# A change to a kernel

A Trainium2 kernel in raw Bass. Each change is traced through the code before it is run; then its result is given, and at the end why.

## The inputs

From the reference program:

~~~python
D_MODEL = 1024
BATCH = 1
SEQ = 256
DEPTH = 1
DEC_BATCH = 1
DEC_SEQ = 64
PAST_LEN = 128
CHUNK = 64
A_HEADS = 8
A_DK = 128
A_DV = 128
D_A = A_HEADS * A_DK
D_B = D_MODEL // 2
CONV_K = 31
N_EXPERTS = 16
N_GROUPS = 4
EXP_PER_GROUP = N_EXPERTS // N_GROUPS
TOP_K = 2
D_FF = D_MODEL
MASK_SCORE = -1.0e4
N_IN = 4 * D_A + 2 * D_B + 2 * D_MODEL
SPLITS = [D_A, 2 * D_A, 3 * D_A, 4 * D_A, 4 * D_A + D_B, 4 * D_A + 2 * D_B,
          4 * D_A + 2 * D_B + D_MODEL]
DN_ALPHA = (2 * DEPTH) ** 0.25
DN_BETA = (8 * DEPTH) ** -0.25
LN_EPS = 1e-5
kernel_name = "hgrn2_conformer_gated_moe_stream_step"
_drawn_inputs = setup_inputs
def setup_inputs(seed: int = 0) -> dict:
    key = jax.random.key(seed)
    ks = jax.random.split(key, 32)
    n = lambda i, s: jax.random.normal(ks[i], s, jnp.float32)
    return {
        "x_prompt": n(0, (BATCH, SEQ, D_MODEL)),
        "x_sample": n(1, (DEC_BATCH, DEC_SEQ, D_MODEL)),
        "state_hgrn": 0.3 * n(2, (DEPTH, DEC_BATCH, A_HEADS, A_DK, A_DV)),
        "state_conv": 0.5 * n(3, (DEPTH, DEC_BATCH, CONV_K - 1, D_B)),
        "ln_in_g": 1.0 + 0.05 * n(4, (D_MODEL,)),
        "ln_in_b": 0.05 * n(5, (D_MODEL,)),
        "w_in": n(6, (DEPTH, D_MODEL, N_IN)) * D_MODEL ** -0.5,
        "lb_logits": 0.5 * n(7, (DEPTH, D_A)),
        "hg_norm_g": 1.0 + 0.05 * n(8, (DEPTH, A_DV)),
        "w_o_a": n(9, (DEPTH, D_A, D_MODEL)) * (D_A ** -0.5 * DN_BETA),
        "conv_w": n(10, (DEPTH, CONV_K, D_B)) * CONV_K ** -0.5,
        "conv_b": 0.02 * n(11, (DEPTH, D_B)),
        "cn_g": 1.0 + 0.05 * n(12, (DEPTH, D_B)),
        "cn_b": 0.05 * n(13, (DEPTH, D_B)),
        "w_o_b": n(14, (DEPTH, D_B, D_MODEL)) * (D_B ** -0.5 * DN_BETA),
        "w_out": n(15, (DEPTH, D_MODEL, D_MODEL)) * (D_MODEL ** -0.5 * DN_BETA),
        "ln1_g": 1.0 + 0.05 * n(16, (DEPTH, D_MODEL)),
        "ln1_b": 0.05 * n(17, (DEPTH, D_MODEL)),
        "w_router": n(18, (D_MODEL, N_EXPERTS)) * D_MODEL ** -0.5,
        "router_bias": 0.01 * n(19, (N_EXPERTS,)),
        "w_gate_e": n(20, (DEPTH, N_EXPERTS, D_MODEL, D_FF)) * D_MODEL ** -0.5,
        "w_up_e": n(21, (DEPTH, N_EXPERTS, D_MODEL, D_FF)) * D_MODEL ** -0.5,
        "w_down_e": n(22, (DEPTH, N_EXPERTS, D_FF, D_MODEL)) * (D_FF ** -0.5 * DN_BETA),
        "ln2_g": 1.0 + 0.05 * n(23, (DEPTH, D_MODEL)),
        "ln2_b": 0.05 * n(24, (DEPTH, D_MODEL)),
    }
def setup_inputs(seed=0):
    import zlib
    import numpy as np
    out = dict(_drawn_inputs(seed))
    spreads = {}
    factors = {'state_hgrn': 6.875, 'hg_norm_g': 4.051, 'conv_b': 4.279, 'cn_g': 4.054, 'cn_b': 3.331}
    for name, (base, spread) in spreads.items():
        noise = np.random.default_rng([zlib.crc32(name.encode()), seed]).standard_normal(out[name].shape)
        drawn = base * np.exp(spread * noise) if base else spread * noise
        out[name] = __import__('jax').numpy.asarray(drawn.astype(out[name].dtype))
    for name, factor in factors.items():
        out[name] = (out[name] * factor).astype(out[name].dtype)
    return out
~~~

## The kernel

This version passes the check below. Parts that the changes do not touch are left out, as marked.

~~~python
from contextlib import ExitStack
import concourse.bass as bass
from concourse import mybir
F32 = mybir.dt.float32
F32R = mybir.dt.float32r
BF16 = mybir.dt.bfloat16
I32 = mybir.dt.int32
ALU = mybir.AluOpType
ACT = mybir.ActivationFunctionType
AX_X = mybir.AxisListType.X
P = 128
D = 1024
KT = D // P
SEQ, DEC = 256, 64
T = SEQ + DEC
HEADS = 8
DB = 512
CT = DB // P
TAPS = 31
HALO = TAPS - 1
UW = HALO + SEQ + HALO + DEC
CW = UW - HALO
# ... lines 23 to 29 left out
PARTS = 12
# ... lines 31 to 34 left out
TILES = [(0, 128), (128, 128), (256, 64)]
LV = [64, 32, 16, 8, 4, 2, 1]
BLK = 64
LW = 7 * BLK
LEVEL_BANKS = [4, 5, 2]
NG = 12
XO = [0] + [256 + i * T for i in range(6)]
# ... lines 42 to 47 stand in the diff
    c = np.zeros((P, CWID), np.float32)
    c[:, 0:P] = np.eye(P)
    c[:, COFF["reset"]:COFF["reset"] + T] = 1.0
    for t0, _ in TILES:
        c[:, COFF["reset"] + t0] = 0.0
    c[:, COFF["tri"]:COFF["tri"] + P] = np.triu(np.ones((P, P)), 1)
    c[:, COFF["i64"]:COFF["i64"] + CAP] = np.arange(CAP)
    c[:, COFF["i16"]:COFF["i16"] + NE] = np.arange(NE)
    c[:, COFF["i4"]:COFF["i4"] + GR] = np.arange(GR)
    s, t = np.arange(P)[:, None] % BLK, np.arange(BLK)[None, :]
# ... lines 58 to 64 stand in the diff
GATE_BANKS = [4, 6, 7, 3]
OA_BANKS = [0, 1, 2, 5]
OB_BANKS = [3, 4, 0, 1]
class Chain:
    def __init__(self, eng, sem, per=0):
        self.eng, self.sem, self.per, self.base, self.n = eng, sem, per, 0, 0
    def turn(self, i):
        self.base, self.n = (i * self.per if self.per else 0), 0
    def __call__(self, ins):
        self.n += 1
        ins.then_inc(self.sem, 1)
        self.eng.wait_ge(self.sem, self.base + self.n)
    def end(self):
        assert self.n == self.per, (self.n, self.per)
def signal(eng, ins, sem, value):
    ins.then_inc(sem, 1)
    eng.wait_ge(sem, value)
def build(nc, a, o):
    with ExitStack() as ctx:
        def sb(name, shape, dt=F32):
            return ctx.enter_context(nc.sbuf_tensor(name, shape, dt))
        def sem(name):
            return ctx.enter_context(nc.semaphore(name))
        with ExitStack() as early:
            x_at, w_at = 8 * D, 16 * D
            split_t, split_x, _, split_w = (early.enter_context(nc.sbuf_tensor(name, [P, n], F32R)) for name, n in (
                ("split_t", x_at), ("split_x", 2 * KT * T), ("split_gap", w_at - x_at - 2 * KT * T), ("split_w", 6 * D)))
        ring = sb("ring", [P, RING, 2, 4, D])
# ... lines 93 to 95 left out
        cst = sb("cst", [P, CWID])
        ones_t = sb("ones", [P, P])
        ones = ones_t[:, :]
        xT = sb("xT", [P, KT, T])
        mid = sb("mid", [P, KT * T + CT * CW + 4 * P])
# ... lines 101 to 108 stand in the diff
        utail = sb("utail", [P, CT, 2, HALO])
# ... lines 110 to 115 stand in the diff
        ar = sb("ar", [P, AR])
        ps = ctx.enter_context(nc.psum_tensor("ps", [P, 8, 512], F32))
        def carve(first, *sizes):
            out, at = [], first
            for n in sizes:
                out.append(ar[:, at:at + n])
                at += n
            assert at <= AR, at
            return out
        ident = cst[:, 0:P]
        reset = cst[:, COFF["reset"]:COFF["reset"] + T]
        tri = cst[:, COFF["tri"]:COFF["tri"] + P]
# ... lines 128 to 136 stand in the diff
        (hq, hk, hV, he, hw, hls, hb, heb, hqeb, hkde, hkT, hAM, hAS, hSA, hosq, hrs, hebl, _, hSst, hSo) = carve(
            0, 2 * T, 2 * T, 384, T, T, T, T, T, T, T, 384, 3 * LW, 384, P, T, T, 4, 892, 2 * P, 2 * P)
        two = lambda v: v.rearrange("p (b n) -> p b n", b=2)
# ... lines 140 to 142 left out
        mTf, sgbf, _, t12f, cnf, csq = carve(0, KT * T, KT * T, 2 * T, 2 * T, CT * T, CT * CW)
        gb1f, ncv = carve(7680, 2 * D, 2 * DB)
        crs = acc
        mT = mTf.rearrange("p (k n) -> p k n", k=KT)
        sgb = sgbf.rearrange("p (k n) -> p k n", k=KT)
        sgl = carve(2 * KT * T, KT * T)[0].rearrange("p (k n) -> p k n", k=KT)
        t12 = t12f.rearrange("p (b n) -> p b n", b=2)
        cn = cnf.rearrange("p (c n) -> p c n", c=CT)
        csq = csq.rearrange("p (c n) -> p c n", c=CT)
        ncv = ncv.rearrange("p (s n) -> p s n", s=2)
        gb1 = gb1f.rearrange("p (g n) -> p g n", g=2)
        x1 = mid[:, 0:3 * D].rearrange("p (t n) -> p t n", t=3)
        g2 = mid[:, 3 * D:4 * D]
        x1T = xT
        b2, yaccf, wrt, rb, L16, S16, Z16, M16, N16, O1, O2, GT16, PS6, G3, G4, rt, cur, cnt, cnti, eXT0, ehs, eh, ehT, eos, ePm, eGm, eGT = carve(
            0, D, 3 * D, KT * NE, NE, *[48] * 8, 72, 24, 24, 144, 18, 20, 4, KT * P, D, D, KT * P, D, 384, 384, 384)
        yacc = yaccf.rearrange("p (t n) -> p t n", t=3)
        eXT = [v.rearrange("p (k n) -> p k n", k=KT) for v in (eXT0, xT[:, :, :].rearrange("p k n -> p (k n)")[:, 0:KT * P])]
        ehT = ehT.rearrange("p (k n) -> p k n", k=KT)
        ePm, eGm, eGT = (v.rearrange("p (t n) -> p t n", t=3) for v in (ePm, eGm, eGT))
        wrt = wrt.rearrange("p (k n) -> p k n", k=KT)
        L16, S16, Z16, M16, N16, O1, O2, GT16 = (v.rearrange("p (t n) -> p t n", t=3) for v in (L16, S16, Z16, M16, N16, O1, O2, GT16))
        PS6 = PS6.rearrange("p (m s) -> p m s", s=6)
        G3 = G3.rearrange("p (t g) -> p t g", t=6)
        G4 = G4.rearrange("p (t g) -> p t g", t=6)
# ... lines 168 to 178 stand in the diff
            sem(n) for n in ("xh_ready", "xl_ready", "whi_ready", "wlo_ready", "uhi_ready", "ulo_ready", "thi_ready", "tlo_ready"))
        wg_in = [sem(f"wg_in{b}") for b in range(2)]
        wb_in = sem("wb_in")
        yb_done, mb_ready = sem("yb_done"), sem("mb_ready")
        wh_in = [sem(f"wh_in{b}") for b in range(2)]
        st_in = [sem(f"st_in{b}") for b in range(2)]
        names = ("f_done q_done v_done ls_ready w_ready k_ready b_ready dr_ready dl_ready E_ready q_sb ac_ready "
                 "kde_ready xr_ready xk_ready a_done am_ready as_ready qeb_ready kdec_ready kT_done kT_sb s_done sa_sb o_done "
                 "osq_ready rms_done rstd_ready rstd_exp o_out so_ready so_stored hc_dve hp_dve hc_act hp_act hc_pool hp_pool v_sb round")
        h = {n: sem(n) for n in names.split()}
        tailT_done, tail_stored = sem("tailT_done"), sem("tail_stored")
        cmean_done, cdiff_ready, csq_ready, cvar_done, crs_ready, cz_ready, cn_ready = (
            sem(n) for n in ("cmean_done", "cdiff_ready", "csq_ready", "cvar_done", "crs_ready", "cz_ready", "cn_ready"))
        wt_in = [sem(f"wt_in{j}") for j in range(4)]
        t_done, sgt_ready, og_ready, oa_done, m_ready = sem("t_done"), sem("sgt_ready"), sem("og_ready"), sem("oa_done"), sem("m_ready")
        wo_in = sem("wo_in")
        gb1_in, gb2_in, router_in = (sem(n) for n in ("gb1_in", "gb2_in", "router_in"))
        mix_done, var1, rstd1, x1_ready, x1T_done, x1T_sb = (sem(n) for n in ("mix_done", "var1", "rstd1", "x1_ready", "x1T_done", "x1T_sb"))
        yacc_ready = sem("yacc_ready")
        logit_done, lmax_ready, lexp_ready, chosen, pos_done, routed = (
            sem(n) for n in ("logit_done", "lmax_ready", "lexp_ready", "chosen", "pos_done", "routed"))
        group_in = [sem(f"group_in{g}") for g in range(SLOTS)]
        names = ("group_used pick_ready gpick_ready eXT_done eXT_a eXT_b eGT_done eGT_sb silu_ready eh_ready ehT_done ehT_a ehT_b "
                 "eos_ready y_done y_added pick_step gpick_step y_back")
        e = {n: sem(n) for n in names.split()}
        var2, rstd2, y_ready, y_stored = (sem(n) for n in ("var2", "rstd2", "y_ready", "y_stored"))
# ... lines 205 to 208 left out
        def flat(v):
            return v.rearrange("p k n -> p (k n)")
        su = ring[:, 3].rearrange("p b k n -> p (b k n)").rearrange("p (c s k n) -> p c s k n", c=CT, s=2, k=KT)
# ... lines 212 to 215 left out
        SLOT, PC = 8 * D, D
        xhF, xh = parts(split_x, 0, KT * T)
        _, xl = parts(split_x, KT * T, KT * T)
        whF, wh = parts(split_w, 0, 3 * PC)
        _, wl = parts(split_w, 3 * PC, 3 * PC)
        pieces = [[parts(split_t, (4 * bb + q) * PC, PC) for q in range(4)] for bb in range(2)]
        t_hi, t_lo = [z[0:2] for z in pieces], [z[2:4] for z in pieces]
        piece = lambda v, q: v[:, q * PC:q * PC + PC]
        u_hi = [[(piece(whF, q), piece(wh, q)) for q in range(2)], t_hi[0]]
        u_lo = [[(None, piece(wl, q)) for q in range(2)], t_lo[0]]
        xhk, xhkF, xlk = (v.rearrange("p (k n) -> p k n", k=KT) for v in (xh, xhF, xl))
        sh = slots[:, :, :].rearrange("p b (s k n) -> p b s k n", s=4, k=KT)
        stl = slots[:, :, 0:24 * P].rearrange("p b (k n) -> p b k n", n=P)
        so = ring[:, 2].rearrange("p b k n -> p (b k) n")
# ... lines 230 to 253 stand in the diff
                sp.dma_start(flat(su[:, c, 0]), cols(UA0, c)).then_inc(wu_in[c], 16)
                sp.dma_start(flat(su[:, c, 1]), cols(UB0, c)).then_inc(wu_in[c], 16)
            def load_head(i, b):
                c = 2 * i + b
                for s, first in ((0, F0), (1, Q0), (3, V0)):
                    sp.dma_start(flat(sh[:, b, s]), cols(first, c)).then_inc(wh_in[b], 16)
            def load_state(i, b):
                sp.dma_start(hSst[:, b, :], a["state_hgrn"][0, 0, bass.ds(2 * i + b, 1)].rearrange("o p n -> (o p) n")).then_inc(st_in[b], 16)
            def load_pair(b, tiles):
                for s, c in enumerate(tiles):
                    sp.dma_start(flat(stl[:, b, 8 * s:8 * s + 8]), column(w_in_c, c)).then_inc(wg_in[b], 16)
# ... lines 265 to 274 stand in the diff
                sp.dma_start(sob[k], w_ob_k[:, k]).then_inc(wb_in, 16)
            with sp.Fori(1, 4) as i:
                for b in range(2):
                    sp.wait_ge(h["v_done"], 2 * i + b - 1)
                    load_head(i, b)
# ... lines 280 to 298 left out
            sp.dma_start(flat(so), w_out_k).then_inc(wo_in, 16)
# ... lines 300 to 307 left out
            sp.dma_start(gb1[:, 0, :], bcast(a["ln1_g"][0], D)).then_inc(gb1_in, 16)
            sp.dma_start(gb1[:, 1, :], bcast(a["ln1_b"][0], D)).then_inc(gb1_in, 16)
            sp.wait_ge(cn_ready, 8)
            sp.dma_start(g2, bcast(a["ln2_g"][0], D)).then_inc(gb2_in, 16)
            experts = [a[n] for n in ("w_gate_e", "w_up_e", "w_down_e")]
            def load_group(i, g):
                src = experts[g % PARTS // 4]
                sp.dma_start(wslot[:, g % SLOTS, :], column(src, 4 * (2 * i + g // PARTS) + g % 4)).then_inc(group_in[g % SLOTS], 16)
# ... lines 316 to 325 left out
            sp.dma_start(rb, bcast(a["router_bias"], NE)).then_inc(router_in, 16)
# ... lines 327 to 329 left out
            sp.dma_start(b2, bcast(a["ln2_b"][0], D)).then_inc(gb2_in, 16)
# ... lines 331 to 347 left out
            for t, (t0, c) in enumerate(TILES):
                sp.wait_ge(y_ready, t + 1)
                dst = o["y_prompt"][0, t0:t0 + c] if t < 2 else o["y_sample"][0]
                sp.dma_start(dst, yacc[0:c, t, :]).then_inc(y_stored, 16)
            sp.wait_ge(y_stored, 48)
        @block.tensor
# ... lines 354 to 365 stand in the diff
                    pe.wait_ge(ready, t + 1)
                    for hf in range(2):
                        bank = banks[2 * t + hf]
                        if bank in banks[:2 * t + hf]:
                            pe.wait_ge(copied, banks.index(bank) + 1)
# ... lines 371 to 384 stand in the diff
                    pe.wait_ge(h["ls_ready"], 2 * i + b)
                project(0, piece(wh, 0), piece(wl, 0)).then_inc(h["f_done"], 1)
            def cur_q(i, b, first, after_rms):
                pe.wait_ge(wlo_ready, 2 * (2 * i + b) + 2)
# ... lines 389 to 392 left out
                project(1, piece(wh, 1), piece(wl, 1)).then_inc(h["q_done"], 1)
            def value_tile(b, t):
                t0, n = TILES[t]
                for k in range(KT):
# ... lines 397 to 403 stand in the diff
                value_tile(b, 1)
                value_tile(b, 2).then_inc(h["v_done"], 1)
            def levels(i, b, first):
# ... lines 407 to 412 left out
                for t, (t0, n) in enumerate(TILES):
                    bank = LEVEL_BANKS[t]
                    for lv in range(1, 8):
                        for m in range(n // BLK):
                            s0 = t0 + BLK * m
# ... lines 418 to 421 left out
                            last = mm(ps[BLK * m:BLK * m + BLK, bank, (lv - 1) * BLK:lv * BLK], lo, ro, True, True)
                    if t < 2:
                        last = mm(ps[0:BLK, bank, LW:LW + BLK], X[b][:, t0:t0 + BLK], X[b][:, t0 + BLK:t0 + 2 * BLK], True, True)
                    if t:
                        last.then_inc(h["a_done"], 1)
            def prev_kT(i, b, first):
# ... lines 428 to 430 left out
                for t, (t0, n) in enumerate(TILES):
                    last = pe.transpose(ps[0:n, 7, t * P:t * P + P], hkde[:, t0:t0 + n], ident)
                last.then_inc(h["kT_done"], 1)
            def prev_states(i, b):
# ... lines 435 to 437 left out
                for t, (t0, n) in enumerate(TILES):
                    last = mm(ps[:, 7, t * P:t * P + P], hkT[0:n, t, :], hV[0:n, t, :], True, True)
                last.then_inc(h["s_done"], 1)
            def prev_out(i, b, first):
# ... lines 442 to 449 left out
                mm(ps[:, 6, 0:128], hV[:, 0, :], hAS[:, 0, :], True, True)
                mm(ps[:, 6, 128:256], hSA, hqeb[:, 128:256], True, False)
                mm(ps[:, 6, 128:256], hV[:, 1, :], hAS[:, 1, :], False, True)
                mm(ps[:, 6, 256:320], hSst[:, b, :], hqeb[:, 256:320], True, False)
                pe.wait_ge(h["as_ready"], 2 * n1 + 2)
                mm(ps[:, 6, 256:320], hV[0:64, 2, :], hAS[0:64, 2, 0:64], False, True).then_inc(h["o_done"], 1)
            def rms(i, b):
                n1 = 2 * i + b
                pe.wait_ge(h["q_sb"], n1 + 2)
# ... lines 459 to 465 stand in the diff
                    rms(*pprev)
                if prev:
                    prev_kT(*prev, first_prev)
                    levels(*prev, first_prev)
                    prev_states(*prev)
                if pprev:
                    cur_q(*cur, False, True)
                cur_v(*cur, first)
# ... lines 474 to 501 left out
            mm(ps[:, 4, 0:T], ones, hosq, True, True).then_inc(h["rms_done"], 1)
# ... lines 503 to 577 left out
            def logits(t):
                t0, n = TILES[t]
# ... lines 580 to 594 left out
            mm(ps[:, 0, 2 * NE:3 * NE], ones, rt[:, 1, 1, :], False, True).then_inc(pos_done, 1)
# ... lines 596 to 642 left out
            def scatter(n):
                pe.wait_ge(e["eos_ready"], n + 1)
                pe.wait_ge(e["eGT_sb"], n + 1)
                for t, (_, c) in enumerate(TILES):
                    for hf in range(2):
# ... lines 648 to 650 left out
                        mm(ps[0:c, 4 + j % 2, :], eGT[:, t, 0:c], eos[:, hf * 512:hf * 512 + 512], True, True).then_inc(e["y_done"], 1)
# ... lines 652 to 656 left out
            def last_scatter(n):
                pe.wait_ge(e["eos_ready"], n + 1)
                for t, (_, c) in enumerate(TILES):
                    for hf in range(2):
                        mm(ps[0:c, 2 * t + hf, :], eGT[:, t, 0:c], eos[:, hf * 512:hf * 512 + 512], False, True).then_inc(e["y_done"], 1)
# ... lines 662 to 695 left out
            with pe.If(more != 0):
# ... lines 697 to 702 left out
                for t, (_, c) in enumerate(TILES):
                    for hf in range(2):
                        last = mm(ps[0:c, 2 * t + hf, :], ident[0:c, 0:c], yacc[0:c, t, hf * 512:hf * 512 + 512], True, True)
                last.then_inc(e["y_back"], 1)
# ... lines 707 to 735 stand in the diff
                act.wait_ge(wu_in[c], 32)
                if c >= 2:
                    act.wait_ge(u_done, c - 1)
# ... lines 739 to 742 left out
                for q in range(2):
                    signal(act, act.activation(u_hi[c % 2][q][1], su[:, c, q].rearrange("p k n -> p (k n)"), ACT.Copy), uhi_ready, 2 * c + q + 1)
            def t_high(i, b, first=False):
                n = 2 * i + b
                act.wait_ge(wg_in[b], i * 32 + 32)
                if not first:
# ... lines 749 to 756 stand in the diff
                n = 2 * i + b
                cc.turn(n)
                act.wait_ge(h["f_done"], n + 1)
# ... lines 760 to 764 left out
                cc(act.activation(hw, ps[:, 0, 0:T], ACT.Exp, scale=-1.0))
                cc(act.activation(he, he, ACT.Exp, scale=-1.0))
                cc(act.activation(he, he, ACT.Ln, bias=one1[:, :]))
                signal(act, act.activation(hw, hw, ACT.Ln, scale=lb[:, bass.ds(n, 1)], bias=one1[:, :]), h["w_ready"], n + 1)
            def q_copy(i, b, first):
# ... lines 770 to 774 left out
                signal(act, act.activation(hq[:, b, :], ps[:, 1, 0:T], ACT.Copy, scale=QSCALE), h["q_sb"], n + 1)
            def key_exp(i, b):
                n = 2 * i + b
                act.wait_ge(h["ls_ready"], n + 1)
                signal(act, act.activation(hk[:, b, :], hk[:, b, :], ACT.Exp, bias=lnolb[:, bass.ds(n, 1)]), h["k_ready"], n + 1)
# ... lines 780 to 929 left out
            step(act.activation(crs, ps[:, 7, 0:CW], ACT.Ln, bias=eps1[:, :], scale=1.0 / DB))
            signal(act, act.activation(crs, crs, ACT.Exp, scale=-0.5), crs_ready, 1)
            act.preload_act_table_set("silu_and_others")
            act.wait_ge(cz_ready, 1)
            for c in range(CT):
                for s, (dst, src) in enumerate(((slice(0, SEQ), slice(0, SEQ)), (slice(SEQ, T), slice(SEQ + HALO, CW)))):
                    signal(act, act.activation(cn[:, c, dst], cT[:, c, src], ACT.Silu, scale=vt[:, c, 32:33], bias=vt[:, c, 33:34]), cn_ready, 2 * c + s + 1)
            act.wait_ge(tailT_done, 1)
            for s in range(2):
# ... lines 939 to 945 stand in the diff
            act.wait_ge(x1_ready, 3)
            for t, (_, n) in enumerate(TILES):
                signal(act, act.activation(yacc[0:n, t, :], x1[0:n, t, :], ACT.Copy, scale=ALPHA), yacc_ready, t + 1)
            def gather_copy(n, b):
                act.wait_ge(e["eXT_done"], n + 1)
                signal(act, act.activation(eXT[b][:, 0:4, :], ps[:, 4, :].rearrange("p (k n) -> p k n", k=4), ACT.Copy), e["eXT_a"], n + 1)
# ... lines 952 to 954 left out
            def hidden_copy(n):
                act.wait_ge(e["ehT_done"], n + 1)
                signal(act, act.activation(ehT[:, 0:4, :], ps[:, 0, :].rearrange("p (k n) -> p k n", k=4), ACT.Copy), e["ehT_a"], n + 1)
                act.wait_ge(e["eGT_done"], n + 1)
                signal(act, act.activation(eGT[:, :, :].rearrange("p t n -> p (t n)")[:, 0:T], ps[:, 2, 0:T], ACT.Copy), e["eGT_sb"], n + 1)
            def down_copy(n):
                act.wait_ge(e["group_used"], PARTS * n + 12)
                signal(act, act.activation(eos, ps[:, 6:8, :].rearrange("p b n -> p (b n)"), ACT.Copy), e["eos_ready"], n + 1)
# ... lines 963 to 982 left out
            with act.If(more != 0):
                with act.Fori(1, ROUNDS) as r:
                    with act.Fori(0, PAIRS // 2) as i:
                        late_pair(PAIRS // 2 * r + i, 0)
# ... lines 987 to 995 stand in the diff
                n = 2 * i + b
                cc.turn(n)
                pool.wait_ge(h["b_ready"], n + 1)
                for lv, hs in enumerate(LV):
# ... lines 1000 to 1002 left out
                    ins = pool.tensor_tensor(xv, bv[:, :, hs - 1:hs].to_broadcast([P, w // (2 * hs), hs]), bv[:, :, 0:hs], ALU.subtract)
                    if lv < 6:
                        cc(ins)
                signal(pool, ins, h["dl_ready"], n + 1)
            def key_side(i, b):
# ... lines 1008 to 1010 left out
                for lv, hs in enumerate(LV):
# ... lines 1012 to 1014 left out
                    ins = pool.tensor_tensor(xv, xv, kv, ALU.mult)
                    if lv < 6:
                        cc(ins)
                signal(pool, ins, h["xk_ready"], n + 1)
# ... lines 1019 to 1030 left out
            def last_sums(i, b):
# ... lines 1032 to 1036 left out
                signal(pool, pool.tensor_tensor(hAS[0:BLK, 2, 0:BLK], am[:, 0:BLK], am[:, BLK:2 * BLK], ALU.add), h["as_ready"], 2 * n + 2)
                pc.end()
            def head_turn(cur, prev, first_prev=False):
                if cur:
                    key_decay(*cur)
# ... lines 1042 to 1044 left out
                if cur:
                    key_side(*cur)
# ... lines 1047 to 1053 left out
        def _(dve):
            step = Chain(dve, dve_step)
            step(dve.memset(one1[:, :], 1.0))
            step(dve.memset(eps1[:, :], EPS))
            step(dve.memset(mv[:, :, :], 1.0))
            step(dve.memset(ones, 1.0))
            signal(dve, dve.memset(uc[:, :, 0:HALO], 0.0), setup_done, 1)
            def norm_stats(halves, t, n, ch):
                for hf in range(2):
                    ch(dve.bn_stats(stats[0:n, t, hf, :], halves[hf]))
            def norm_apply(dst, src, t, n, g, b, rstd, ready, ch):
# ... lines 1065 to 1084 stand in the diff
                signal(dve, dve.tensor_tensor(piece(wl, q), sh[:, b, q].rearrange("p k n -> p (k n)"), piece(whF, q), ALU.subtract), wlo_ready, 2 * n + q + 1)
            def u_low(c):
# ... lines 1087 to 1104 stand in the diff
            pc = Chain(dve, h["hp_dve"], 1)
            def forget_in(i, b, first):
                n = 2 * i + b
                cc.turn(n)
                dve.wait_ge(h["w_ready"], n + 1)
                cc(dve.scalar_tensor_tensor(hls, ps[:, 0, 0:T], 0.0, he, ALU.min, ALU.subtract))
                if not first:
                    dve.wait_ge(h["a_done"], 2 * n - 2)
                signal(dve, dve.tensor_tensor(hk[:, b, :], hls, ps[:, 0, 0:T], ALU.subtract), h["ls_ready"], n + 1)
                cc(dve.tensor_tensor(hls, hls, hw, ALU.add))
# ... lines 1115 to 1117 left out
                signal(dve, dve.tensor_tensor_scan(hb, reset, hls, 0.0, ALU.mult, ALU.add), h["b_ready"], n + 1)
            def level_decay(i, b):
                n = 2 * i + b
                for lv, hs in enumerate(LV):
# ... lines 1122 to 1124 left out
                    ins = dve.tensor_tensor(xv[:, :, hs:2 * hs], bv[:, :, hs:2 * hs], bv[:, :, hs - 1:hs].to_broadcast([P, w // (2 * hs), hs]), ALU.subtract)
                    if lv < 6:
                        cc(ins)
                signal(dve, ins, h["dr_ready"], n + 1)
            def query_side(i, b):
# ... lines 1130 to 1132 left out
                for lv, hs in enumerate(LV):
# ... lines 1134 to 1136 left out
                    ins = dve.tensor_tensor(xv, xv, qv, ALU.mult)
# ... lines 1138 to 1276 left out
            for c in range(CT):
                ins = dve.tensor_tensor(cT[:, c, :], cT[:, c, :], crs, ALU.subtract)
# ... lines 1279 to 1284 left out
            for c in range(CT):
                ins = dve.tensor_tensor(cT[:, c, :], cT[:, c, :], crs, ALU.mult)
# ... lines 1287 to 1370 left out
            def picks(n, p):
                pk.turn(n)
                pk(dve.tensor_copy(cur, rt[:, :, :, bass.ds(2 * p, 2)]))
                for t in range(3):
                    for m in range(2):
                        ins = dve.tensor_scalar(ePm[:, t, 64 * m:64 * m + 64], i64, cur[:, 0, t, m:m + 1], cur[:, 1, t, m:m + 1], ALU.is_equal, ALU.mult)
# ... lines 1377 to 1380 left out
            def gate_picks(n, used=None):
# ... lines 1382 to 1384 left out
                for t in range(3):
                    for m in range(2):
                        ins = dve.tensor_scalar(eGm[:, t, 64 * m:64 * m + 64], i64, cur[:, 0, t, m:m + 1], cur[:, 2, t, m:m + 1], ALU.is_equal, ALU.mult)
# ... lines 1388 to 1440 left out
            def stats2(t, n, ch, round_done):
                norm_stats([ps[0:n, 2 * t, :], ps[0:n, 2 * t + 1, :]], t, n, ch)
                signal(dve, dve.bn_aggr(mv[0:n, t, :], stats[0:n, t, :, :].rearrange("p s n -> p (s n)")), var2, 3 * round_done + t + 1)
            for t, (_, c) in enumerate(TILES):
# ... lines 1445 to 1447 left out
            with dve.If(more != 0):
                for t, (_, c) in enumerate(TILES):
                    for hf in range(2):
                        signal(dve, dve.tensor_copy(yacc[0:c, t, hf * 512:hf * 512 + 512], ps[0:c, 2 * t + hf, :]), e["y_added"], 6 * (PAIRS - 1) + 2 * t + hf + 1)
                with dve.Fori(1, ROUNDS) as r:
                    dve.tensor_scalar(rt[:, 0], rt[:, 0], float(-CAP), None, ALU.add).then_inc(h["round"], 1)
# ... lines 1454 to 1456 left out
                        late_pair(i, r, 1)
                dve.wait_ge(e["y_back"], 1)
                for t, (_, c) in enumerate(TILES):
# ... lines 1460 to 1465 stand in the diff
_OUTS = [("y_prompt", (1, SEQ, D)), ("y_sample", (1, DEC, D)), ("new_hgrn_prompt", (1, 1, HEADS, P, P)), ("new_conv_prompt", (1, 1, HALO, DB)),
         ("new_hgrn_sample", (1, 1, HEADS, P, P)), ("new_conv_sample", (1, 1, HALO, DB))]
def kernel(**inputs):
    import numpy as _np
# ... lines 1470 to 1473 left out
    given = {n: _np.ascontiguousarray(inputs[n]) for n in _INS}
    given["consts"], given["masks"] = shape_constants()
    for n in ("w_in", "w_o_a"):
        w = given[n][0]
        given[n] = _np.ascontiguousarray(w.reshape(KT, P, -1, P).transpose(2, 1, 0, 3)).reshape(-1, P, KT * P)
# ... lines 1479 to 1484 stand in the diff
    for name, shape in _OUTS:
        o[name] = nc.dram_tensor(f"out_{name}", shape, F32, kind="ExternalOutput").ap()
    build(nc, a, o)
    r = _run(nc, [arrays], core_ids=[0])
    return tuple(r.results[0][f"out_{name}"] for name, _ in _OUTS)
~~~

## The check

Each version is built for the chip and then run in the instruction-level simulator with its race detector on. The run must end, and the outputs must be finite and agree with the reference within bounds. A version can fail by a data race, a semaphore race, a deadlock, NaN or inf, wrong values, a read of memory that it has not written, or a refusal by the build. The simulator fills memory that was never written with NaN and refuses most reads of bytes that still belong to an earlier tile. The race detector takes semaphore waits and drains, with what follows from them, as order. Queue order serves between TensorE's matmuls and transposes, except in the row-tile case below; on another engine it does not order a compute instruction's write after an earlier compute instruction's read, whatever the distance. It also counts as data races, when nothing orders them, two engines on one PSUM bank and 32-partition quadrant, reads included; two matmuls from different row tiles of one tiling mode into one bank and quadrant; and two Pool instructions in which different Q7 cores both read or both write the same 16 partitions, the cores being counted from each operand's start partition. A wait on an engine's compute instruction covers its earlier compute instructions. Most reads of SBUF or PSUM bytes last written under another tensor's name are refused, padding included.

## Change 1, to the kernel above

~~~diff
--- before.py
+++ after.py
@@ -42,6 +42,7 @@
 XW = 256 + 6 * T
 COFF = {"ident": 0, "reset": 128, "tri": 128 + T, "i64": 256 + T, "i16": 320 + T, "i4": 336 + T}
 CWID = 340 + T
+PV, PH, PG, PB, PARAMS = 0, CT * 64, CT * 64 + 9, CT * 64 + 17, CT * 64 + 25
 Q0, F0, V0, G0, UA0, UB0, GA0, GB0 = 0, D, 2 * D, 3 * D, 4 * D, 4 * D + DB, 5 * D, 6 * D
 def shape_constants():
     import numpy as np
@@ -58,7 +59,7 @@
     m = [(s // (2 * h) == t // (2 * h)) & (s % (2 * h) < h) & (t % (2 * h) >= h) for h in LV[1:]]
     m.append(s == t)
     return c, np.stack(m, 1).reshape(P, LW).astype(np.float32)
-X0_BANKS = [0, 1, 2, 3, 0, 1]
+DVE_COPIES = (1, 4, 6)
 X1_BANKS = [6, 7, 0, 1, 2, 3]
 LOGIT_BANKS = [6, 7, 4]
 U_BANKS = [(0, 1), (2, 3), (5, 7), (1, 3)]
@@ -101,8 +102,10 @@
         oT = mid[:, 0:KT * T].rearrange("p (k n) -> p k n", k=KT)
         cT = mid[:, KT * T:KT * T + CT * CW].rearrange("p (c n) -> p c n", c=CT)
         mask = mid[:, KT * T + CT * CW:KT * T + CT * CW + LW // 2].bitcast(BF16)
-        vt = sb("vt", [P, CT, 64])
-        hv = sb("hv", [P, 9])
+        params = sb("params", [P, PARAMS])
+        vt = params[:, PV:PH].rearrange("p (c n) -> p c n", c=CT)
+        hv = params[:, PH:PG]
+        g_in, b_in = params[:, PG:PB], params[:, PB:PARAMS]
         lb = sb("lb", [P, 8])
         olb = sb("olb", [P, 8])
         lnolb = sb("lnolb", [P, 8])
@@ -110,6 +113,7 @@
         stats = sb("stats", [P, 3, 2, 6])
         mv = sb("mv", [P, 3, 2])
         rstd3 = sb("rstd3", [P, 3])
+        shift0 = sb("shift0", [P, 1])
         one1 = sb("one1", [P, 1])
         eps1 = sb("eps1", [P, 1])
         AR = 11950
@@ -128,9 +132,8 @@
         i64 = cst[:, COFF["i64"]:COFF["i64"] + CAP]
         i16 = cst[:, COFF["i16"]:COFF["i16"] + NE]
         i4 = cst[:, COFF["i4"]:COFF["i4"] + GR]
-        x0f, gb0, rows_a, hrows_a, maskf = carve(0, 3 * D, 2 * D, DB, P, LW)
+        x0f, _, maskf = carve(0, 3 * D, 2 * D + DB + P, LW)
         x0 = x0f.rearrange("p (t n) -> p t n", t=3)
-        gb0 = gb0.rearrange("p (g n) -> p g n", g=2)
         ucf, sgu_f, acc, alI = carve(9100, CT * UW, 2 * T, CW, P)
         uc = ucf.rearrange("p (b n) -> p b n", b=CT)
         sgu = sgu_f.rearrange("p (b n) -> p b n", b=2)
@@ -168,11 +171,12 @@
         rt = rt.rearrange("p (w t n) -> p w t n", w=3, t=3)
         cur = cur.rearrange("p (w t e) -> p w t e", w=3, t=3)
         flag = cnti[:, 0:1].bitcast(I32)
-        const_in, mask_in, rows_in, gb0_in = (sem(n) for n in ("const_in", "mask_in", "rows_in", "gb0_in"))
+        const_in, ident_in, mask_in, params_in = (sem(n) for n in ("const_in", "ident_in", "mask_in", "params_in"))
+        wf_in, wq_in = sem("wf_in"), sem("wq_in")
         x_in = [sem(f"x_in{t}") for t in range(3)]
         setup_done, dve_step, act_step = sem("setup_done"), sem("dve_step"), sem("act_step")
-        var0, rstd0, x0_ready, x0T_done, x0T_sb = (sem(n) for n in ("var0", "rstd0", "x0_ready", "x0T_done", "x0T_sb"))
-        rowsT_done, params_ready = sem("rowsT_done"), sem("params_ready")
+        var0, rstd0, x0_mid, x0_ready, x0T_done = (sem(n) for n in ("var0", "rstd0", "x0_mid", "x0_ready", "x0T_done"))
+        params_ready = sem("params_ready")
         wu_in = [sem(f"wu_in{c}") for c in range(CT)]
         u_done, sgu_ready, u_ready, conv_done, conv_step = (sem(n) for n in ("u_done", "sgu_ready", "u_ready", "conv_done", "conv_step"))
         xh_ready, xl_ready, whi_ready, wlo_ready, uhi_ready, ulo_ready, thi_ready, tlo_ready = (
@@ -230,24 +234,27 @@
         sob = [rf[:, at:at + D] for at in (*[SLOT + 2 * KT * T + k * D for k in range(3)], 3 * SLOT + 3 * D)]
         xp = a["x_prompt"][0].rearrange("(t p) n -> t p n", p=P)
         xs = a["x_sample"][0]
+        XH, XT, XL = [0] * KT, [0] * KT, [0] * KT
+        act_n = dve_n = 0
+        for k in range(KT):
+            act_n += 1
+            XH[k] = act_n
+            if k in DVE_COPIES:
+                dve_n += 1
+            else:
+                act_n += 1
+                XT[k] = act_n
+            dve_n += 1
+            XL[k] = dve_n
         block = ctx.enter_context(nc.Block())
         def bcast(v, n):
             return v.rearrange("(o n) -> o n", o=1).to_broadcast([P, n])
         @block.sync
         def _(sp):
-            sp.dma_start(x0[:, 0, :], xp[0]).then_inc(x_in[0], 16)
-            sp.dma_start(x0[:, 1, :], xp[1]).then_inc(x_in[1], 16)
+            for t in range(2):
+                sp.dma_start(x0[:, t, :], xp[t]).then_inc(x_in[t], 16)
             sp.dma_start(x0[0:DEC, 2, :], xs).then_inc(x_in[2], 16)
-            sp.dma_start(cst[:, :], a["consts"]).then_inc(const_in, 16)
-            sp.dma_start(gb0[:, 0, :], bcast(a["ln_in_g"], D)).then_inc(gb0_in, 16)
-            sp.dma_start(gb0[:, 1, :], bcast(a["ln_in_b"], D)).then_inc(gb0_in, 16)
-            sp.dma_start(rows_a[0:TAPS, :], a["conv_w"][0]).then_inc(rows_in, 16)
-            sp.dma_start(rows_a[31:32, :], a["conv_b"]).then_inc(rows_in, 16)
-            sp.dma_start(rows_a[32:33, :], a["cn_g"]).then_inc(rows_in, 16)
-            sp.dma_start(rows_a[33:34, :], a["cn_b"]).then_inc(rows_in, 16)
-            sp.dma_start(rows_a[34:64, :], a["state_conv"][0, 0]).then_inc(rows_in, 16)
-            sp.dma_start(hrows_a[0:8, :], a["lb_logits"].rearrange("o (h n) -> (o h) n", h=8)).then_inc(rows_in, 16)
-            sp.dma_start(hrows_a[8:9, :], a["hg_norm_g"]).then_inc(rows_in, 16)
+            sp.dma_start(ident, a["consts"][:, 0:P]).then_inc(ident_in, 16)
             def cols(first, c):
                 return column(w_in_c, first // P + c)
             def load_u(c):
@@ -265,10 +272,13 @@
             def load_oa(n):
                 at = stl[:, 1, 16:24] if n in (1, 7) else stl[:, 0, 16:24] if n in (0, 6) else stl[:, n // 2 - 1, 8 * (n % 2):8 * (n % 2) + 8]
                 sp.dma_start(flat(at), column(w_oa_c, n)).then_inc(wt_in[0 if n < 2 else 1 if n < 6 else n - 4], 16)
-            load_head(0, 0)
+            sp.dma_start(flat(sh[:, 0, 0]), cols(F0, 0)).then_inc(wf_in, 16)
+            sp.dma_start(flat(sh[:, 0, 1]), cols(Q0, 0)).then_inc(wq_in, 16)
+            sp.dma_start(flat(sh[:, 0, 3]), cols(V0, 0)).then_inc(wh_in[0], 16)
+            sp.dma_start(cst[:, P:CWID], a["consts"][:, P:CWID]).then_inc(const_in, 16)
+            load_head(0, 1)
             sp.dma_start(maskf, a["masks"]).then_inc(mask_in, 16)
-            load_head(0, 1)
-            sp.wait_ge(x0T_done, 6)
+            sp.wait_ge(x0T_done, KT)
             for b in range(2):
                 load_state(0, b)
             for k in range(3):
@@ -354,12 +364,6 @@
         def _(pe):
             def mm(out, lhsT, rhs, start, stop):
                 return pe.matmul(out, lhsT, rhs, start=start, stop=stop)
-            pe.wait_ge(const_in, 16)
-            pe.wait_ge(rows_in, 112)
-            pe.wait_ge(setup_done, 1)
-            for c in range(CT):
-                pe.transpose(ps[:, 7, c * 64:c * 64 + 64], rows_a[0:64, c * P:c * P + P], ident[0:64, 0:64])
-            pe.transpose(ps[:, 7, 256:265], hrows_a[0:9, :], ident[0:9, 0:9]).then_inc(rowsT_done, 1)
             def to_features(src, ready, done, copied, banks, first=0, end=3):
                 for t in range(first, end):
                     n = TILES[t][1]
@@ -371,14 +375,32 @@
                         for k in range(4):
                             last = pe.transpose(ps[:, bank, k * P:k * P + n], src[0:n, t, (4 * hf + k) * P:(4 * hf + k + 1) * P], ident[0:n, 0:n])
                         last.then_inc(done, 1)
-            to_features(x0, x0_ready, x0T_done, x0T_sb, X0_BANKS)
+            pe.wait_ge(ident_in, 16)
+            for t, (ready, value) in enumerate(((x0_mid, 2), (x0_ready, 1), (x0_ready, 2))):
+                t0, n = TILES[t]
+                pe.wait_ge(ready, value)
+                for k in range(KT):
+                    last = pe.transpose(ps[:, k, t0:t0 + n], x0[0:n, t, k * P:(k + 1) * P], ident[0:n, 0:n])
+                    if t == 2:
+                        last.then_inc(x0T_done, 1)
             def project(bank, hi, lo):
                 for k in range(KT):
                     for j, (w, x) in enumerate(((hi, xhk), (lo, xhk), (hi, xlk))):
                         last = mm(ps[:, bank, 0:T], w[:, k * P:k * P + P], x[:, k, :], k == 0 and j == 0, k == KT - 1 and j == 2)
                 return last
-            pe.wait_ge(x0T_sb, 6)
-            pe.wait_ge(xl_ready, 6)
+            def first_f():
+                for k in range(KT):
+                    pe.wait_ge(xh_ready, XH[k])
+                    if k == 0:
+                        pe.wait_ge(xh_ready, XT[0])
+                    mm(ps[:, 0, 0:T], wh[:, k * P:k * P + P], xhk[:, k, :], k == 0, False)
+                for k in range(KT):
+                    pe.wait_ge(xl_ready, XL[k])
+                    mm(ps[:, 0, 0:T], wh[:, k * P:k * P + P], xlk[:, k, :], False, False)
+                pe.wait_ge(wlo_ready, 1)
+                for k in range(KT):
+                    last = mm(ps[:, 0, 0:T], wl[:, k * P:k * P + P], xhk[:, k, :], False, k == KT - 1)
+                last.then_inc(h["f_done"], 1)
             def cur_f(i, b, first):
                 pe.wait_ge(wlo_ready, 2 * (2 * i + b) + 1)
                 if not first:
@@ -397,7 +419,7 @@
                     last = mm(ps[0:n, 3, t * P:t * P + P], xT[:, k, t0:t0 + n], sh[:, b, 3, k, :], k == 0, k == KT - 1)
                 return last
             def cur_v(i, b, first):
-                pe.wait_ge(wh_in[b], i * 48 + 48)
+                pe.wait_ge(wh_in[b], i * 48 + (16, 48)[b])
                 if not first:
                     pe.wait_ge(h["v_sb"], 2 * i + b)
                 value_tile(b, 0)
@@ -459,7 +481,10 @@
                 pe.wait_ge(h["osq_ready"], n1 + 1)
                 mm(ps[:, 1, 0:T], ones, hosq, True, True).then_inc(h["rms_done"], 1)
             def head_turn(cur, prev, pprev, first=False, first_prev=False):
-                cur_f(*cur, first)
+                if first:
+                    first_f()
+                else:
+                    cur_f(*cur, first)
                 if first or first_prev:
                     cur_q(*cur, first, False)
                 if pprev:
@@ -707,29 +732,27 @@
         @block.scalar
         def _(act):
             step = Chain(act, act_step)
+            act.dma_start(params[:, :], a["params"]).then_inc(params_in, 16)
             act.preload_act_table_set("natural_log_exp_and_others")
             act.wait_ge(setup_done, 1)
-            def rstd_of(var, ready, ch):
-                for t in range(3):
-                    act.wait_ge(var, t + 1)
-                    ch(act.activation(rstd3[:, t:t + 1], mv[:, t, 1:2], ACT.Ln, bias=eps1[:, :]))
-                    signal(act, act.activation(rstd3[:, t:t + 1], rstd3[:, t:t + 1], ACT.Exp, scale=-0.5), ready, t + 1)
-            rstd_of(var0, rstd0, step)
-            def copy_features(dst, done, copied, banks, high=None):
+            def rstd_of(var, ready, ch, t):
+                act.wait_ge(var, t + 1)
+                ch(act.activation(rstd3[:, t:t + 1], mv[:, t, 1:2], ACT.Ln, bias=eps1[:, :]))
+                signal(act, act.activation(rstd3[:, t:t + 1], rstd3[:, t:t + 1], ACT.Exp, scale=-0.5), ready, t + 1)
+            def copy_features(dst, done, copied, banks):
                 for t, (t0, n) in enumerate(TILES):
                     for hf in range(2):
                         act.wait_ge(done, 2 * t + hf + 1)
                         src = ps[:, banks[2 * t + hf], :].rearrange("p (k n) -> p k n", k=4)[:, :, 0:n]
-                        if high is not None:
-                            signal(act, act.activation(high[:, 4 * hf:4 * hf + 4, t0:t0 + n], src, ACT.Copy), xh_ready, 2 * t + hf + 1)
                         signal(act, act.activation(dst[:, 4 * hf:4 * hf + 4, t0:t0 + n], src, ACT.Copy), copied, 2 * t + hf + 1)
-            copy_features(xT, x0T_done, x0T_sb, X0_BANKS, xhk)
             cc = Chain(act, h["hc_act"], 6)
             pc = Chain(act, h["hp_act"], 1)
             def w_high(i, b, q, first=False):
                 n = 2 * i + b
-                act.wait_ge(wh_in[b], i * 48 + 48)
-                if not first:
+                if first:
+                    act.wait_ge((wf_in, wq_in)[q], 16)
+                else:
+                    act.wait_ge(wh_in[b], i * 48 + (16, 48)[b])
                     act.wait_ge(h[("f_done", "q_done")[q]], n)
                 signal(act, act.activation(piece(wh, q), sh[:, b, q].rearrange("p k n -> p (k n)"), ACT.Copy), whi_ready, 2 * n + q + 1)
             def u_high(c):
@@ -749,8 +772,19 @@
                     act.wait_ge(t_done, 2 * n - 2)
                 for q in range(2):
                     signal(act, act.activation(t_hi[1 - b][q][1], stl[:, b, 8 * q:8 * q + 8].rearrange("p k n -> p (k n)"), ACT.Copy), thi_ready, 2 * n + q + 1)
-            for q in range(2):
-                w_high(0, 0, q, True)
+            rstd_of(var0, rstd0, step, 0)
+            act.wait_ge(x0_mid, 1)
+            signal(act, act.activation(x0[:, 0, :], x0[:, 0, :], ACT.Identity, scale=rstd3[:, 0:1], bias=shift0[:, :]), x0_mid, 2)
+            rstd_of(var0, rstd0, step, 1)
+            w_high(0, 0, 0, True)
+            rstd_of(var0, rstd0, step, 2)
+            w_high(0, 0, 1, True)
+            act.wait_ge(params_in, 16)
+            for k in range(KT):
+                act.wait_ge(x0T_done, k + 1)
+                signal(act, act.activation(xhk[:, k, :], ps[:, k, 0:T], ACT.Identity, scale=g_in[:, k:k + 1], bias=b_in[:, k:k + 1]), xh_ready, XH[k])
+                if k not in DVE_COPIES:
+                    signal(act, act.activation(xT[:, k, :], ps[:, k, 0:T], ACT.Identity, scale=g_in[:, k:k + 1], bias=b_in[:, k:k + 1]), xh_ready, XT[k])
             act.wait_ge(params_ready, 1)
             step(act.activation(lnolb[:, :], olb[:, :], ACT.Ln))
             def forget(i, b, first):
@@ -939,7 +973,8 @@
                 step(act.activation(ncv[0:HALO, s, :], ps[0:HALO, 6 + s, :], ACT.Copy))
                 act.dma_start(o[("new_conv_prompt", "new_conv_sample")[s]][0, 0], ncv[0:HALO, s, :]).then_inc(tail_stored, 16)
             act.preload_act_table_set("natural_log_exp_and_others")
-            rstd_of(var1, rstd1, step)
+            for t in range(3):
+                rstd_of(var1, rstd1, step, t)
             copy_features(x1T, x1T_done, x1T_sb, X1_BANKS)
             act.wait_ge(lmax_ready, 1)
             signal(act, act.activation(L16, L16, ACT.Exp), lexp_ready, 1)
@@ -987,9 +1022,13 @@
                         late_pair(PAIRS // 2 * r + i, 1)
                 act.wait_ge(var2, 6)
             act.preload_act_table_set("natural_log_exp_and_others")
-            rstd_of(var2, rstd2, step)
+            for t in range(3):
+                rstd_of(var2, rstd2, step, t)
         @block.gpsimd
         def _(pool):
+            pool.wait_ge(wf_in, 16)
+            pool.wait_ge(whi_ready, 1)
+            signal(pool, pool.tensor_tensor(piece(wl, 0), sh[:, 0, 0].rearrange("p k n -> p (k n)"), piece(whF, 0), ALU.subtract), wlo_ready, 1)
             cc = Chain(pool, h["hc_pool"], 12)
             pc = Chain(pool, h["hp_pool"], 5)
             def key_decay(i, b):
@@ -1065,20 +1104,37 @@
                 ch(dve.scalar_tensor_tensor(dst, src, mv[0:n, t, 0:1], g, ALU.subtract, ALU.mult))
                 dve.wait_ge(rstd, t + 1)
                 signal(dve, dve.scalar_tensor_tensor(dst, dst, rstd3[0:n, t:t + 1], b, ALU.mult, ALU.add), ready, t + 1)
-            for t, (_, n) in enumerate(TILES):
-                dve.wait_ge(x_in[t], 16)
-                norm_stats([x0[0:n, t, 0:512], x0[0:n, t, 512:1024]], t, n, step)
-                ins = dve.bn_aggr(mv[0:n, t, :], stats[0:n, t, :, :].rearrange("p s n -> p (s n)"))
-                signal(dve, ins, var0, t + 1)
-            dve.wait_ge(gb0_in, 32)
-            for t, (_, n) in enumerate(TILES):
-                norm_apply(x0[0:n, t, :], x0[0:n, t, :], t, n, gb0[0:n, 0, :], gb0[0:n, 1, :], rstd0, x0_ready, step)
-            def x_low(j):
-                t0, n = TILES[j // 2]
-                hf = j % 2
-                dve.wait_ge(x0T_sb, j + 1)
-                v = lambda m: m[:, 4 * hf:4 * hf + 4, t0:t0 + n]
-                signal(dve, dve.tensor_tensor(v(xlk), v(xT), v(xhkF), ALU.subtract), xl_ready, j + 1)
+            def stats0(t, n, halves):
+                for hf in halves:
+                    step(dve.bn_stats(stats[0:n, t, hf, :], x0[0:n, t, hf * 512:hf * 512 + 512]))
+            def mean0(t, n):
+                signal(dve, dve.bn_aggr(mv[0:n, t, :], stats[0:n, t, :, :].rearrange("p s n -> p (s n)")), var0, t + 1)
+            def normal0(t, n):
+                dve.wait_ge(rstd0, t + 1)
+                signal(dve, dve.tensor_scalar(x0[0:n, t, :], x0[0:n, t, :], mv[0:n, t, 0:1], rstd3[0:n, t:t + 1], ALU.subtract, ALU.mult), x0_ready, t)
+            dve.wait_ge(x_in[0], 16)
+            stats0(0, 128, (0, 1))
+            mean0(0, 128)
+            dve.wait_ge(x_in[1], 16)
+            stats0(1, 128, (0,))
+            dve.wait_ge(rstd0, 1)
+            signal(dve, dve.scalar_tensor_tensor(shift0[:, :], mv[:, 0, 0:1], -1.0, rstd3[:, 0:1], ALU.mult, ALU.mult), x0_mid, 1)
+            stats0(1, 128, (1,))
+            mean0(1, 128)
+            dve.wait_ge(x_in[2], 16)
+            stats0(2, 64, (0, 1))
+            mean0(2, 64)
+            normal0(1, 128)
+            normal0(2, 64)
+            dve.wait_ge(params_in, 16)
+            step(dve.tensor_tensor(lb[:, :], hv[:, 0:8], hv[:, 0:8], ALU.subtract))
+            signal(dve, dve.tensor_scalar(olb[:, :], lb[:, :], -1.0, 1.0, ALU.mult, ALU.add), params_ready, 1)
+            for k in range(KT):
+                if k in DVE_COPIES:
+                    dve.wait_ge(x0T_done, k + 1)
+                    signal(dve, dve.tensor_scalar(xT[:, k, :], ps[:, k, 0:T], g_in[:, k:k + 1], b_in[:, k:k + 1], ALU.mult, ALU.add), xl_ready, XL[k] - 1)
+                dve.wait_ge(xh_ready, max(XH[k], XT[k]))
+                signal(dve, dve.tensor_tensor(xlk[:, k, :], xT[:, k, :], xhkF[:, k, :], ALU.subtract), xl_ready, XL[k])
             def w_low(i, b, q):
                 n = 2 * i + b
                 dve.wait_ge(whi_ready, 2 * n + q + 1)
@@ -1087,18 +1143,12 @@
                 for q in range(2):
                     dve.wait_ge(uhi_ready, 2 * c + q + 1)
                     signal(dve, dve.tensor_tensor(u_lo[c % 2][q][1], su[:, c, q].rearrange("p k n -> p (k n)"), u_hi[c % 2][q][0], ALU.subtract), ulo_ready, 2 * c + q + 1)
-            for j in range(6):
-                x_low(j)
-            for q in range(2):
-                w_low(0, 0, q)
+            dve.wait_ge(wlo_ready, 1)
+            dve.wait_ge(wq_in, 16)
+            w_low(0, 0, 1)
             dve.wait_ge(mask_in, 16)
             step(dve.tensor_copy(mask, maskf))
-            dve.wait_ge(rowsT_done, 1)
-            step(dve.tensor_copy(vt[:, :, :].rearrange("p c n -> p (c n)"), ps[:, 7, 0:256]))
-            step(dve.tensor_copy(hv[:, :], ps[:, 7, 256:265]))
-            step(dve.tensor_tensor(lb[:, :], hv[:, 0:8], hv[:, 0:8], ALU.subtract))
-            signal(dve, dve.tensor_scalar(olb[:, :], lb[:, :], -1.0, 1.0, ALU.mult, ALU.add), params_ready, 1)
-            dve.wait_ge(x0T_done, 6)
+            dve.wait_ge(const_in, 16)
             step(dve.memset(hAS[BLK:P, 0:2, 0:BLK], 0.0))
             signal(dve, dve.memset(hrs, 0.0), h["o_out"], 1)
             cc = Chain(dve, h["hc_dve"], 15)
@@ -1460,6 +1510,7 @@
                     stats2(t, c, vc, 1)
             for t, (_, c) in enumerate(TILES):
                 norm_apply(yacc[0:c, t, :], ps[0:c, 2 * t:2 * t + 2, :].rearrange("p b n -> p (b n)"), t, c, g2[0:c, :], b2[0:c, :], rstd2, y_ready, step)
+_SMALL = ["ln_in_g", "ln_in_b", "lb_logits", "hg_norm_g", "conv_w", "conv_b", "cn_g", "cn_b", "state_conv"]
 _INS = ["x_prompt", "x_sample", "state_hgrn", "state_conv", "ln_in_g", "ln_in_b", "w_in", "lb_logits", "hg_norm_g", "w_o_a",
         "conv_w", "conv_b", "cn_g", "cn_b", "w_o_b", "w_out", "ln1_g", "ln1_b", "w_router", "router_bias", "w_gate_e",
         "w_up_e", "w_down_e", "ln2_g", "ln2_b"]
@@ -1479,6 +1530,11 @@
     given["w_out"] = _np.ascontiguousarray(given["w_out"][0].reshape(KT, P, D).transpose(1, 0, 2)).reshape(P, KT * D)
     for n in ("w_gate_e", "w_up_e", "w_down_e"):
         given[n] = _np.ascontiguousarray(given[n][0].reshape(PAIRS, 2, 4, 2, P, D).transpose(0, 2, 4, 1, 3, 5)).reshape(4 * PAIRS, P, 4 * D)
+    small = {n: given.pop(n) for n in _SMALL}
+    rows = _np.concatenate([small["conv_w"][0], small["conv_b"], small["cn_g"], small["cn_b"], small["state_conv"][0, 0]], 0)
+    given["params"] = _np.ascontiguousarray(_np.concatenate([
+        rows.reshape(64, CT, P).transpose(2, 1, 0).reshape(P, CT * 64), small["lb_logits"].reshape(8, P).T, small["hg_norm_g"].reshape(1, P).T,
+        small["ln_in_g"].reshape(KT, P).T, small["ln_in_b"].reshape(KT, P).T], 1))
     for name, v in given.items():
         arrays[f"in_{name}"] = v
         a[name] = nc.dram_tensor(f"in_{name}", v.shape, mybir.dt.from_np(v.dtype), kind="ExternalInput").ap()
~~~

### Trace

1. The hunks, in order.
- Constants `PV, PH, PG, PB, PARAMS` = 0, 256, 265, 273, 281. `X0_BANKS` is replaced by `DVE_COPIES = (1, 4, 6)`.
- `vt`, `hv`, `g_in` and `b_in` become views of a new tensor `params`. `shift0` [P,1] is new.
- The carve drops `gb0`, `rows_a` and `hrows_a`; `maskf` keeps its offset.
- New semaphores: `ident_in`, `params_in`, `wf_in`, `wq_in`, `x0_mid`. Removed: `rows_in`, `gb0_in`, `x0T_sb`, `rowsT_done`.
- Tables `XH`, `XT`, `XL` hold the wait values for `xh_ready` and `xl_ready`.
- SP: `ident` loads alone; head (0,0) is split over `wf_in`, `wq_in`, `wh_in[0]`; the rest of `cst` loads later; `x0T_done` is awaited at 8.
- PE: the row transposes and three waits go. x0 is transposed into banks 0 to 7, one bank per k. `first_f` is new; the `wh_in` values change.
- ACT: loads `params`, normalises tile 0, copies bank k into `xhk` and, outside `DVE_COPIES`, into `xT`.
- Pool: computes `piece(wl, 0)`.
- DVE: statistics, `shift0`, `normal0`, `lb`/`olb`, the `xT` copies for k in 1, 4, 6, and `xlk`.
- Host: packs `given["params"]`.

2. The tables by hand. k=0: XH=1, XT=2, XL=1. k=1: XH=3, XT=0, XL=3. k=2: 4, 5, 4. k=3: 6, 7, 5. k=4: 8, 0, 7. k=5: 9, 10, 8. k=6: 11, 0, 10. k=7: 12, 13, 11. ACT increments `xh_ready` once per activation and each `signal` waits for exactly that count, 1 to 13. DVE's copy signals `XL[k] - 1` = 2, 6, 9, the count reached at that point. The semaphore values agree.

3. Normalisation of x0. Is tile 0 ordered? DVE `mean0` gives `var0` = 1; ACT `rstd_of(..., 0)` gives `rstd0` = 1; DVE writes `shift0` = -mean·rstd and raises `x0_mid` to 1; ACT waits for 1, writes `x0[:, 0, :]` in place and raises it to 2. DVE's `bn_stats` reads of tile 0 precede the `x0_mid` increment, so the write follows them. The two increments come from different engines, but ACT's is issued only after `act.wait_ge(x0_mid, 1)`, so value 2 has one meaning. `normal0(1)` and `normal0(2)` signal `x0_ready` 1 and 2, which PE awaits for t=1 and t=2. Deadlock? ACT runs `w_high(0, 0, 0, True)` between rstd 1 and rstd 2; it needs only `wf_in`, a DMA that SP issues with no wait before it. No cycle arises.

4. PE transposes. `ps[:, k, t0:t0 + n]` writes columns 0 to 319 of bank k over all 128 partitions. `x0T_done` rises only at t == 2, so value k+1 means the last write to bank k is done; TensorE order covers the earlier tiles. Later transposes go to banks above k, so a reader of bank k does not meet PE there.

5. Readers of bank k in `DVE_COPIES`. Take k=1.
- ACT: `act.wait_ge(x0T_done, k + 1)`, then `act.activation(xhk[:, k, :], ps[:, k, 0:T], ...)`, signalling `xh_ready` = 3.
- DVE: `dve.wait_ge(x0T_done, k + 1)`, then `dve.tensor_scalar(xT[:, k, :], ps[:, k, 0:T], ...)`.
- Does any wait order the two reads of bank 1? DVE's latest wait on ACT before its copy is the one from trip k=0, `xh_ready >= max(1, 2)` = 2. That covers ACT's two reads of bank 0 only. The wait `xh_ready >= 3` stands after the DVE copy, before the `xlk` subtraction.
- In the other direction, ACT's loop waits only on `x0T_done` and on its own `xh_ready`; it has no wait on `xl_ready`. Its earlier waits (`var0` = 3, `params_in`) concern DVE work before the copy, or a DMA.
- Once `xh_ready` reaches 2, ACT goes on to bank 1 at once, while DVE does the k=0 subtraction and then reads bank 1. Nothing places one read before the other.
- Both cover all 128 partitions, so all four quadrants of bank 1. The Trainium skill, page "PSUM — Partial Sum Buffer", states that a ScalarE read and a VectorE read on one bank and quadrant collide, reads against reads included. The check counts the same pair as a data race.
- k=4: DVE has waited for 7 (trip 3), ACT's read of bank 4 is increment 8. k=6: DVE has waited for 10, ACT's read of bank 6 is increment 11. The same gap appears in both.
This is an unordered pair of engines on one PSUM bank, on three banks.

6. `first_f` into bank 0. PE waits `xh_ready` >= 1 and >= 2, so both ACT reads of bank 0 are finished; 0 is not in `DVE_COPIES`. `wh` comes from `w_high(0,0,0)`, earlier on ACT than increment 1, hence covered. `xlk` is guarded by `XL[k]`, and `wl` by `wlo_ready` >= 1 from Pool. The group has one `start=True` at k=0. The last `xl_ready` wait, 11, covers all DVE bank reads and, through `xh_ready` >= 13, all ACT reads, so later matmuls into banks 1, 3 and 7 are safe.

7. `wlo_ready`. Pool gives 1; DVE waits for 1 before `w_low(0, 0, 1)` gives 2. `cur_q` waits for 2. Pool's operands are SBUF and all start at partition 0; the waits on `wf_in` and `whi_ready` precede its reads.

8. `wh_in[0]`. The first round now adds 16, later rounds 48: i=0 waits 16, i=1 waits 64, i=3 waits 160, matching `i * 48 + 16`. For b=1 the values stay 48, 96, 192. Reloads wait on `v_done`, which follows the consumption of the earlier slot contents.

9. Removed waits. PE lost `const_in` and `setup_done`. `ident` now has `ident_in`. `ones` is written by DVE before all its later signals, which PE awaits. `reset` and `i64` are read on DVE after the new `dve.wait_ge(const_in, 16)`, and PE reaches `tri` through later DVE signals. DVE lost `x0T_done` >= 6 before the memsets of `hAS` and `hrs`. `hAS` starts at word 5952 and `hrs` at 6784, beyond x0 (0 to 3071); PE's reads of x0 are also covered through `xh_ready` >= 13. `hAS` overlaps `maskf` (5760 to 6207), whose copy is stepped first.

10. `params`. The host packs 256 + 8 + 1 + 8 + 8 = 281 columns, equal to `PARAMS`, with the same row order for `vt` (rows 32, 33 are `cn_g`, `cn_b`). Both ACT and DVE wait on `params_in` before use. The declared tensor sizes grow by 17 words, 68 bytes, per partition; the full total cannot be formed from the printed lines.

11. Weighing. Counts, layouts and removed waits close. The pair in step 5 lacks order on every schedule, since the detector goes by waits, and it occurs in the opening phase, at bank 1. The forecast is a failure by data race: ScalarE and VectorE both reading PSUM bank 1, then 4 and 6, with nothing between them.

Verdict before the run: it fails with a data race (chance of passing: 4 in 100).

### Result

The version failed with a data race.

~~~text
PsumBankConflict: PSUM bank conflict (core 0): DVE READ(ps) and the earlier Activation READ(ps) both use PSUM bank 1, partitions 0-31, and nothing orders them: the earlier instruction is Activation instruction #13 and engine DVE is only synchronized with Activation instructions through #12.
Prior Instruction I-3471 : ACT Activation wait:S[x0T_done]>=2 out=[dt.float32r@split_x_set+320:[[5120, 128], [1, 320]]] in=[dt.float32@ps_set+512:[[4096, 128], [1, 320]], dt.float32@params_set+274:[[281, 128], [1, 1]], dt.float32@params_set+266:[[281, 128], [1, 1]], 0] func=ActivationFunctionType.Identity  update:S[xh_ready]++1
Current Instruction I-4894 : DVE TensorScalarPtr wait:S[x0T_done]>=2 out=[dt.float32@xT_set+320:[[2560, 128], [1, 320]]] in=[dt.float32@ps_set+512:[[4096, 128], [1, 320]], dt.float32@params_set+266:[[281, 128], [1, 1]], dt.float32@params_set+274:[[281, 128], [1, 1]]] op0=AluOpType.mult reverse0=False op1=AluOpType.add reverse1=False apply_transpose=False is_tensor_scalar_addr=False is_scalar_tensor_tensor=False is_tensor_tensor_scan=False negate_second_output=False  update:S[xl_ready]++1
~~~

## Trying a fix

Step 5 found this fault. DVE instruction I-4894 is synchronised with Activation only through #12; #13, I-3471, reads the same bank 1. DVE must wait for `XH[k]` before its copy, on banks 1, 4 and 6 alike; one wait in its loop supplies that and keeps both readers.

~~~diff
--- before.py
+++ after.py
@@ -1133,4 +1133,5 @@
                 if k in DVE_COPIES:
                     dve.wait_ge(x0T_done, k + 1)
+                    dve.wait_ge(xh_ready, XH[k])
                     signal(dve, dve.tensor_scalar(xT[:, k, :], ps[:, k, 0:T], g_in[:, k:k + 1], b_in[:, k:k + 1], ALU.mult, ALU.add), xl_ready, XL[k] - 1)
                 dve.wait_ge(xh_ready, max(XH[k], XT[k]))
~~~

Waits for 3, 8 and 11 on `xh_ready` put ACT's reads of banks 1, 4 and 6 before DVE's, and ACT reads none of these banks again in that loop. No cycle arises: ACT's loop waits on PE and itself only. Counts and space do not change. The remaining risk is a second fault behind this one, in the split loads or in lines left out that relied on a removed wait. Chance of passing: 83 in 100.

The patched version passed the check.

The run confirms that the added `dve.wait_ge(xh_ready, XH[k])` removes the race, and that no second fault lay behind it in the simulator; the patched version was not run on a chip. The patch cures the fault. It gives up the overlap of DVE's copy with ACT's read on banks 1, 4 and 6. Letting ACT wait for `XL[k] - 1` on `xl_ready` before its read of those banks would order each pair the other way; that was not run.

## Why change 1 failed

The deciding rule is that two engines may not use one PSUM bank and quadrant unordered, reads included. It comes from the check and from the Trainium skill, page "PSUM — Partial Sum Buffer".

Before the change, ACT alone read the x0 banks, in `copy_features`; DVE took `xT` from SBUF after `x0T_sb`.

A chip would be harmed whenever the two reads overlap: that page reports a collision error and mostly wrong read data (not run on a chip here).

The trace in hindsight. Step 5 decided it. Step 9 gives two false offsets: by the printed carve `hAS` starts at word 5632 and `hrs` at 6464, not at 5952 and 6784. Both still lie beyond x0 and `hAS` still overlaps `maskf`, so what the step concludes from them stands. Step 1 counts three waits gone from PE; the diff also deletes those on `x0T_sb` and `xl_ready`. The same gap on banks 4 and 6 was not reported by the failing run; in the patched version the one added wait orders all three pairs. Step 9 read `reset` and `i64` from their printed lines and rested on left-out lines for PE's use of `tri`. The patched version leaves those waits unchanged and passed, which settles them for the simulator only.

To carry over. When the evacuation of PSUM is split between ScalarE and VectorE, list the readers of each bank: a shared wait on the producing matmul or transpose does not order two readers against each other. Check that each bank and quadrant has one engine using it, or that semaphore waits or drains, with what follows from them, order the accesses of any two engines, reads and writes alike.
